# A change to a kernel

A Trainium2 kernel in raw Bass for eight cores. Each change is traced through the code before it is run; then its result is given, and at the end why.

## The inputs

From the reference program:

~~~python
D_MODEL = 1024
BATCH = 4
SEQ = 4096
DEPTH = 1
LRU_WIDTH = D_MODEL // 2
LRU_BLOCKS = 8
LRU_BLOCK_DIM = LRU_WIDTH // LRU_BLOCKS
CONV_WIDTH = 4
RG_C = 8.0
LRU_MIN_RAD = 0.9
LRU_MAX_RAD = 0.999
RET_HEADS = 8
RET_HEAD_DIM = 64
RET_WIDTH = RET_HEADS * RET_HEAD_DIM
CHUNK = 128
ROPE_BASE = 10000.0
D_FF = 4 * D_MODEL
EPS = 1e-6
IN_SPLITS = (LRU_WIDTH, LRU_WIDTH, RET_WIDTH, RET_WIDTH, RET_WIDTH, RET_WIDTH, D_MODEL, D_MODEL)
D_IN = sum(IN_SPLITS)
def setup_inputs(seed: int = 0) -> dict:
    key = jax.random.key(seed)
    ks = jax.random.split(key, 20)
    L = DEPTH
    def nrm(k, shape, fan_in):
        return jax.random.normal(k, shape, jnp.float32) * fan_in ** -0.5
    u = jax.random.uniform(ks[9], (L, LRU_WIDTH), jnp.float32)
    rad2 = u * (LRU_MAX_RAD ** 2 - LRU_MIN_RAD ** 2) + LRU_MIN_RAD ** 2
    a_real = 0.5 * jnp.log(rad2)
    lru_lambda = -jnp.log(jnp.expm1(-a_real))
    return {
        "x": jax.random.normal(ks[0], (BATCH, SEQ, D_MODEL), jnp.float32),
        "norm1_g": 1.0 + 0.05 * jax.random.normal(ks[1], (L, D_MODEL), jnp.float32),
        "w_in": nrm(ks[2], (L, D_MODEL, D_IN), D_MODEL),
        "conv_w": nrm(ks[3], (L, CONV_WIDTH, LRU_WIDTH), CONV_WIDTH),
        "conv_b": 0.02 * jax.random.normal(ks[4], (L, LRU_WIDTH), jnp.float32),
        "lru_wr": nrm(ks[5], (L, LRU_BLOCKS, LRU_BLOCK_DIM, LRU_BLOCK_DIM), LRU_BLOCK_DIM),
        "lru_br": 0.02 * jax.random.normal(ks[6], (L, LRU_BLOCKS, LRU_BLOCK_DIM), jnp.float32),
        "lru_wi": nrm(ks[7], (L, LRU_BLOCKS, LRU_BLOCK_DIM, LRU_BLOCK_DIM), LRU_BLOCK_DIM),
        "lru_bi": 0.02 * jax.random.normal(ks[8], (L, LRU_BLOCKS, LRU_BLOCK_DIM), jnp.float32),
        "lru_lambda": lru_lambda,
        "w_branch_a": nrm(ks[10], (L, LRU_WIDTH, D_MODEL), LRU_WIDTH),
        "w_branch_b": nrm(ks[11], (L, RET_WIDTH, D_MODEL), RET_WIDTH),
        "w_out": nrm(ks[12], (L, D_MODEL, D_MODEL), D_MODEL),
        "norm2_g": 1.0 + 0.05 * jax.random.normal(ks[13], (L, D_MODEL), jnp.float32),
        "w_ff1": nrm(ks[14], (L, D_MODEL, D_FF), D_MODEL),
        "w_ff2": nrm(ks[15], (L, D_FF, D_MODEL), D_FF),
        "norm_f_g": 1.0 + 0.05 * jax.random.normal(ks[16], (D_MODEL,), jnp.float32),
    }
~~~

## The kernel

This version passes the check below. Parts that the changes do not touch are left out, as marked.

~~~python
import contextlib
import math
import numpy as np
import concourse.bass as bass
import concourse.mybir as mybir
from concourse.bass_utils import run_bass_kernel_spmd
F32 = mybir.dt.float32
BF16 = mybir.dt.bfloat16
AF = mybir.ActivationFunctionType
ALU = mybir.AluOpType
AX = mybir.AxisListType
D = 1024
# ... lines 13 to 15 left out
T = 512
NST = TOK // T
NALL = 2 * NST
LAST = NALL - 1
# ... lines 20 to 25 left out
        self.sems = sems
        self.seen = {}
    def wait_ge(self, name, val):
        if self.seen.get(name, 0) < val:
            self.seen[name] = val
            self.e.wait_ge(self.sems[name], val)
def pe_walk(do):
    def stats(nm, st, *chunks):
        for c in chunks:
            do(nm, st, c)
# ... lines 36 to 56 stand in the diff
        do("k", st, 3)
        do("gate", st, 3)
# ... lines 59 to 71 stand in the diff
    do("gate", st, 1)
# ... lines 73 to 80 stand in the diff
    do("v", st, 3)
    do("tq", st, 0)
    do("ga", st, 0)
    do("ga", st, 1)
    do("sc", st, 0)
    do("ga", st, 2)
    do("ga", st, 3)
    do("tq", st, 1)
    for t in range(4):
# ... lines 90 to 117 stand in the diff
                do("n2", st, j - 1)
        if nx:
            do("xa", nx, 0)
# ... lines 121 to 153 left out
def build_nc():
    nc = bass.Bass("TRN2", target_bir_lowering=False)
    def din(name, shape, dt=F32):
        return nc.dram_tensor(name, list(shape), dt, kind="ExternalInput").ap()
# ... lines 158 to 164 left out
    def sb(name, shape, dt=F32):
# ... lines 166 to 168 left out
    def heads(ap):
        return ap.rearrange("p (h d) -> p h d", h=8)
# ... lines 171 to 184 left out
    v_t = [sb(f"v_t{t}", [128, T], BF16) for t in range(4)]
    kdm = [sb(f"kdm{i}", [128, T], BF16) for i in range(2)]
    sgr = [sb(f"sgr{t}", [128, T]) for t in range(4)]
    rt = [[sb(f"rt{i}", [128, T]) for i in range(2)], [sgr[2], sgr[3]]]
    xa_ext = [sb(f"xa_ext{j}", [128, T + 3]) for j in range(4)]
    rl = [sb(f"rl{i}", [128, T]) for i in range(2)]
    gg = [sb(f"gg{i}", [128, T]) for i in range(2)] + [sgr[0], sgr[1]]
    L4b = [sb(f"L4_{i}", [128, T]) for i in range(2)]
    R = sb("R", [128, 3840])
    Rb = R.bitcast(BF16)
    def deep(i):
        return hidf[:, i * T:(i + 1) * T]
# ... lines 197 to 207 left out
    kvt = R[:, 0:T].rearrange("p (j n) -> p j n", j=4)
    tmp2 = R[:, T:2 * T]
    sqr = R[:, 2 * T:3 * T]
# ... lines 211 to 213 left out
    scT = [Rb[:, (10 + 2 * i) * T:(12 + 2 * i) * T].rearrange("p (a j n) -> p a j n", a=2, j=4) for i in range(2)]
# ... lines 215 to 222 stand in the diff
    stbf = [sb(f"stbf{i}", [128, 4, 128], BF16) for i in range(2)]
# ... lines 224 to 244 left out
    PB = [nc.alloc_psum_tensor(f"psP{i}", [128, 512], F32).ap() for i in range(2)]
    FB = [nc.alloc_psum_tensor(f"psF{i}", [128, 512], F32).ap() for i in range(2)]
# ... lines 247 to 254 left out
    for kind, st, i in walk:
        if kind in ("n1", "n2", "nf"):
# ... lines 257 to 259 left out
    for st in range(NALL):
        if st <= NST:
            h_no["n1", st] = len(h_no)
        if st >= NST:
            if st < LAST:
# ... lines 265 to 267 left out
    for st in range(NALL):
# ... lines 269 to 275 stand in the diff
            rope_no[nm, st, t] = len(rope_no)
    def ropes_upto(st):
        return 4 * st + 4 if st < NST else 4 * NST + 8 * (st - NST) + 8
# ... lines 279 to 285 stand in the diff
        held[bank] = u
# ... lines 287 to 294 stand in the diff
        elif kind in ("gate", "sc"):
            fill("X", (kind, st, i))
            fill("Y", (kind, st, i))
        elif kind in ("pa", "pb"):
# ... lines 299 to 304 stand in the diff
        n, c = 4 * st + i, 4 * m + i
        if nm in ("q", "k"):
            return "d_rope", rope_no[u] + 1
        if nm == "v":
            return "a_v", n + 1
        if nm == "gr":
            return "d_gr", c + 1
        if nm == "xa":
# ... lines 313 to 318 stand in the diff
            return "d_kv", st + 1
# ... lines 320 to 323 left out
        if nm == "gate":
# ... lines 325 to 331 left out
        if nm in ("pa", "pb", "wo", "f2"):
# ... lines 333 to 338 left out
        return (tile, BLK[kind] + (i // 4 if kind in ("sa", "sb", "pa", "pb", "wo", "f1", "f2") else 0))
    def finished(kind, st, i):
        m = st - NST
        if kind in ("sa", "sb", "pa", "pb", "wo"):
# ... lines 343 to 350 left out
    for pos, (kind, st, i) in enumerate(walk):
        if kind in BLK:
# ... lines 353 to 360 left out
    for key in w_order:
        if key not in w_place:
            s = min(range(4), key=lambda s: w_end[in_slot[s]][0])
            w_loads.append((key[1], s, in_slot[s], w_end[in_slot[s]][1]))
# ... lines 365 to 371 stand in the diff
        part = "a" if c < 4 else "b" if c < 8 else "c"
        if st > NST + 1:
            return "l_ya" if c < 4 else "l_yb", 16 * (st - NST - 1)
        return f"l_x{part}{st % 2}", 16 * (st // 2 + 1)
# ... lines 376 to 382 stand in the diff
             + ["l_xa0", "l_xa1", "l_xb0", "l_xb1", "l_xc0", "l_xc1", "l_ya", "l_yb", "l_ca", "l_cb", "l_cs", "s_oa", "s_ob"]
             + [f"l_w{i}" for i in range(4)] + [f"l_i{i}" for i in range(4)] + [f"l_c{b}" for b in range(30)])
    stack = contextlib.ExitStack()
    with stack:
        sems = {n: stack.enter_context(nc.semaphore(n)) for n in names}
        block = stack.enter_context(nc.Block())
        @block.sync
        def _(sync):
            q = Queue(sync, sems)
            def load_x(st):
                b = st % 2
                if st >= 2:
                    q.wait_ge("a_sq", stat_no["n1", st - 2, 7] + 1)
                    q.wait_ge("d_h", 8 * h_no["n1", st - 2] + 8)
                sync.dma_start(out=xbuf[b][:, 0:4 * T], in_=x_d[st][:, 0:4 * T]).then_inc(sems[f"l_xa{b}"], 16)
                sync.dma_start(out=xbuf[b][:, 4 * T:8 * T],
                               in_=x_d[st][:, 4 * T:8 * T]).then_inc(sems[f"l_xb{b}"], 16)
# ... lines 400 to 433 left out
        def _(pe):
# ... lines 435 to 439 left out
            def bank(b, u):
                if prior[b, u] is not None:
# ... lines 442 to 450 stand in the diff
                    q.wait_ge("d_one", 1)
# ... lines 452 to 455 left out
            def by_channel(nm, st, i):
# ... lines 457 to 462 left out
                ins.then_inc(sems["pe_" + nm], 1)
            def by_token(nm, st, t):
# ... lines 465 to 470 left out
                ins.then_inc(sems["pe_" + nm], 1)
            def gate(st, j):
# ... lines 473 to 481 left out
            def kv_prefix(st):
                q.wait_ge("p_kdc", 4 * st + 4)
                q.wait_ge("a_v", 4 * st + 4)
# ... lines 485 to 539 left out
            def branch(nm, st, j):
                wab = weights(nm, st, j).rearrange("p (s c n) -> p s c n", s=2, c=4)
                cols = slice((j % 4) * 128, (j % 4 + 1) * 128)
                if nm == "pa":
                    q.wait_ge("p_ya", 4 * (st - NST) + 4)
                else:
                    q.wait_ge("a_yb", 4 * (st - NST) + 4)
# ... lines 547 to 550 left out
                ins.then_inc(sems["pe_" + nm], 1)
            def w_out(st, j):
                w3 = v3(weights("wo", st, j), 8)
                out = two(("wo", st, j))
                for c in range(8):
                    q.wait_ge("p_m", 8 * (st - NST) + c + 1)
# ... lines 557 to 567 left out
            def ffn2(st, z):
                w3 = v3(weights("f2", st, z), 32)
# ... lines 570 to 576 stand in the diff
                if part == 3:
                    ins.then_inc(sems["pe_f2"], 1)
            def do(kind, st, i):
                if kind in ("n1", "n2", "nf"):
                    stat(kind, st, i)
                elif kind in ("xa", "ga", "sa", "sb"):
# ... lines 583 to 607 left out
        def _(a):
            q = Queue(a, sems)
            held_set = [""]
            def tables(*names):
                if held_set[0] not in names:
                    held_set[0] = names[0]
                    a.preload_act_table_set(names[0])
            EXP, SQRT, LN, GELU = ("exp_and_others", "sqrt_and_others", "natural_log_exp_and_others",
                                   "gelu_apprx_tanh_and_others")
            def square(nm, st, c):
                k = stat_no[nm, st, c]
                if nm == "n1":
                    q.wait_ge(*x_in(st, c))
                else:
                    q.wait_ge("d_wo" if nm == "n2" else "d_f2", 8 * (st - NST) + c + 1)
                if k >= 3:
                    q.wait_ge("pe_st", k - 2)
                a.activation(out=sqb[:, k % 3, :], in_=xT[st % 2][:, c, :], func=AF.Square).then_inc(sems["a_sq"], 1)
            def norm(nm, st):
# ... lines 627 to 638 left out
                a.activation(out=rstd[w], in_=SB_, func=AF.Ln, bias=epsc, scale=1.0).then_inc(sems["a_ln"], 1)
                q.wait_ge("a_ln", i + 1)
                a.activation(out=rstd[w], in_=rstd[w], func=AF.Exp, scale=-0.5).then_inc(sems["a_rs"], 1)
            def xa(st, j):
                n = 4 * st + j
                q.wait_ge("pe_xa", n + 1)
# ... lines 645 to 657 stand in the diff
                if n == 0:
# ... lines 659 to 668 left out
                a.activation(out=lru(L2d, L22, st, j), in_=GX, func=AF.Tanh, bias=hbr[:, j:j + 1],
                             scale=0.5).then_inc(sems["a_tr"], 1)
# ... lines 671 to 674 left out
                elif j >= 2:
                    q.wait_ge("p_ya", 4 * m + j - 1)
                else:
                    q.wait_ge("pe_o", 4 * m)
                a.activation(out=lru(L3d, L32, st, j), in_=GY, func=AF.Tanh, bias=hbi[:, j:j + 1],
                             scale=0.5).then_inc(sems["a_ti"], 1)
            def decays(st, j):
                n = 4 * st + j
                L2, L4 = lru(L2d, L22, st, j), lru(L4d, L4b, st, j)
                q.wait_ge("a_tr", n + 1)
                if st > NST:
                    q.wait_ge("d_sc", n - 1)
                elif st > 0:
                    q.wait_ge("d_sc", n - 3)
                tables(EXP, LN)
                a.activation(out=L4, in_=L2, func=AF.Exp, bias=n4sp[:, j:j + 1],
                             scale=n4sp[:, j:j + 1]).then_inc(sems["a_a"], 1)
                a.activation(out=L2, in_=L2, func=AF.Exp, bias=n8sp[:, j:j + 1],
                             scale=n8sp[:, j:j + 1]).then_inc(sems["a_a2"], 1)
            def factor(st, j):
                n = 4 * st + j
                L2 = lru(L2d, L22, st, j)
                q.wait_ge("a_a2", n + 1)
                tables(SQRT)
                a.activation(out=L2, in_=L2, func=AF.Sqrt, bias=sixt, scale=-1.0 / 16.0).then_inc(sems["a_mu"], 1)
            def gelu(st, j):
                m = st - NST
                q.wait_ge("pe_ga", 4 * m + j + 1)
                if m > 0:
                    q.wait_ge("p_ya", 4 * m)
# ... lines 705 to 711 stand in the diff
                q.wait_ge("pe_gr", 4 * m + t + 1)
                q.wait_ge("p_rope", ropes_upto(st))
                if m > 0:
                    q.wait_ge("p_yb", 4 * m)
# ... lines 716 to 722 stand in the diff
                q.wait_ge("pe_tq", c + 1)
                if c >= 1:
                    q.wait_ge("pe_sc", c)
                if st > NST:
                    q.wait_ge("p_ya", 4 * (st - NST) + 4)
                a.copy(out=qTs, in_=pT[:, 0:4, :]).then_inc(sems["a_qt"], 1)
                a.copy(out=kTs, in_=pT[:, 4:8, :]).then_inc(sems["a_kt"], 1)
            def ret_square(st, t):
                c = 4 * (st - NST) + t
# ... lines 732 to 738 stand in the diff
                    q.wait_ge("pe_o", c - 1)
                a.copy(out=stbf[c % 2], in_=st32).then_inc(sems["a_stb"], 1)
            def ret_norm(st, t):
                c = 4 * (st - NST) + t
                q.wait_ge("d_rd", c + 1)
                tables(LN)
                a.activation(out=ssq, in_=ssq, func=AF.Ln, bias=epsc, scale=1.0 / 64.0).then_inc(sems["a_l2"], 1)
                q.wait_ge("a_l2", c + 1)
                a.activation(out=ssq, in_=ssq, func=AF.Exp, bias=lnq, scale=-0.5).then_inc(sems["a_e2"], 1)
            def ret_out(st, t):
                q.wait_ge("pe_ty", 4 * (st - NST) + t + 1)
# ... lines 750 to 771 stand in the diff
                part = slice(half * 4 * T, (half + 1) * 4 * T)
                a.dma_start(out=out_d[m][:, part],
                            in_=xbuf[st % 2][:, part]).then_inc(sems["s_ob" if half else "s_oa"], 16)
# ... lines 775 to 793 stand in the diff
                value(st, 2)
# ... lines 795 to 819 stand in the diff
                qk(st, 0)
                for j in range(4):
                    gelu(st, j)
# ... lines 823 to 865 stand in the diff
                nx = st + 1 if st < LAST else None
                for c in range(8):
                    square("n2", st, c)
                if nx:
                    xa(nx, 0)
# ... lines 871 to 912 left out
            a.activation(out=nsp, in_=lam, func=AF.Exp, scale=-1.0).then_inc(sems["a_sp"], 1)
            q.wait_ge("a_sp", 1)
            q.wait_ge("d_one", 5)
            a.activation(out=nsp, in_=nsp, func=AF.Ln, bias=onec, scale=1.0).then_inc(sems["a_sp"], 1)
# ... lines 917 to 930 left out
        def _(v):
            q = Queue(v, sems)
            def apply_h(nm, st, c):
# ... lines 934 to 947 left out
            def apply_out(st, c):
                q.wait_ge("a_rs", norm_no["nf", st] + 1)
                x = xT[st % 2][:, c, :]
                v.scalar_tensor_tensor(out=x, in0=x, scalar=gf[:, c:c + 1], in1=rstd[0], op0=ALU.mult,
                                       op1=ALU.mult).then_inc(sems["d_xf"], 1)
            def conv(st, j):
                n, xc = 4 * st + j, lru(xc4, xc2, st, j)
                q.wait_ge("a_xa", n + 1)
# ... lines 956 to 964 left out
                v.tensor_scalar(out=xc, in0=xa_ext[j][:, 0:T], scalar1=convw[:, j, 0:1], scalar2=convb[:, j:j + 1],
                                op0=ALU.mult, op1=ALU.add).then_inc(sems["d_cv"], 1)
                for k in range(1, 4):
                    q.wait_ge("d_cv", 4 * n + k)
                    v.scalar_tensor_tensor(out=xc, in0=xa_ext[j][:, k:k + T], scalar=convw[:, j, k:k + 1], in1=xc,
                                           op0=ALU.mult, op1=ALU.add).then_inc(sems["d_cv"], 1)
            def gated(st, j):
                L3 = lru(L3d, L32, st, j)
                q.wait_ge("a_ti", 4 * st + j + 1)
                v.scalar_tensor_tensor(out=L3, in0=L3, scalar=1.0, in1=lru(xc4, xc2, st, j), op0=ALU.add,
                                       op1=ALU.mult).then_inc(sems["d_u"], 1)
            def scan(st, j):
                n, L3 = 4 * st + j, lru(L3d, L32, st, j)
                q.wait_ge("p_um", n + 1)
                q.wait_ge("a_a", n + 1)
                if st > 0:
                    q.wait_ge("p_hs", n - 3)
                if st == NST:
                    q.wait_ge("d_flag", 1)
                v.tensor_tensor_scan(out=L3, data0=lru(L4d, L4b, st, j), data1=L3, initial=hstate[:, j:j + 1],
                                     op0=ALU.mult, op1=ALU.add).then_inc(sems["d_sc"], 1)
            def rope(nm, st, t):
# ... lines 987 to 993 stand in the diff
                q.wait_ge("pe_" + nm, 4 * (st if nm == "k" else st - NST) + t + 1)
# ... lines 995 to 999 left out
                v.tensor_tensor(out=heads(r1), in0=P3, in1=cs, op=ALU.mult).then_inc(sems["d_r1"], 1)
                v.tensor_tensor(out=heads(r2)[:, :, 0:32], in0=P3[:, :, 32:64], in1=s_lo,
                                op=ALU.mult).then_inc(sems["d_r1"], 1)
                v.tensor_tensor(out=heads(r2)[:, :, 32:64], in0=P3[:, :, 0:32], in1=s_hi,
                                op=ALU.mult).then_inc(sems["d_rope"], 1)
            def state_add(i, u):
                q.wait_ge("pe_kv", i + 1)
# ... lines 1007 to 1013 stand in the diff
# ... lines 1014 to 1019 left out
                v.tensor_tensor(out=st32, in0=st32, in1=kvt, op=ALU.add).then_inc(sems["d_st"], 1)
# ... lines 1021 to 1027 stand in the diff
                q.wait_ge("l_cb", 16)
                q.wait_ge("a_kt", c + 1)
                if st > NST:
                    q.wait_ge("p_ya", 4 * (st - NST) + 4)
# ... lines 1032 to 1040 left out
            def ret_sum(st, t):
                q.wait_ge("a_s2", 4 * (st - NST) + t + 1)
                v.tensor_reduce(out=ssq, in_=heads(sqr), op=ALU.add, axis=AX.X).then_inc(sems["d_rd"], 1)
            def ret_scale(st, t):
                c = 4 * (st - NST) + t
# ... lines 1046 to 1057 stand in the diff
                                       op1=ALU.mult).then_inc(sems["d_" + nm], 1)
# ... lines 1059 to 1065 stand in the diff
                    state_add(st - 1, ("kvp", st - 1, 0))
                rope("k", st, 0)
                conv(st, 1)
# ... lines 1069 to 1107 stand in the diff
                decayed_scores(st, 0)
# ... lines 1109 to 1119 left out
            def merge(st):
# ... lines 1121 to 1134 stand in the diff
                        apply_h("n1", nx, j)
            def ffn(st):
                nx = st + 1 if st < LAST else None
                for c in range(8):
                    apply_h("n2", st, c)
# ... lines 1140 to 1220 left out
        def _(p):
            q = Queue(p, sems)
            def load_x(st):
                b = st % 2
                q.wait_ge("s_oa", 16 * (st - 2 - NST + 1))
                p.dma_start(out=xbuf[b][:, 0:4 * T], in_=x_d[st][:, 0:4 * T]).then_inc(sems["l_ya"], 16)
                q.wait_ge("s_ob", 16 * (st - 2 - NST + 1))
                q.wait_ge("d_rope", ropes_upto(st - 2))
                p.dma_start(out=xbuf[b][:, 4 * T:XW], in_=x_d[st][:, 4 * T:XW]).then_inc(sems["l_yb"], 16)
            def conv_bf16(st, j):
# ... lines 1231 to 1242 left out
            def gated_in(st, j):
                n, L3 = 4 * st + j, lru(L3d, L32, st, j)
                q.wait_ge("d_u", n + 1)
                q.wait_ge("a_mu", n + 1)
                p.tensor_tensor(out=L3, in0=L3, in1=lru(L2d, L22, st, j), op=ALU.mult).then_inc(sems["p_um"], 1)
            def carry(st, j):
                q.wait_ge("d_sc", 4 * st + j + 1)
                p.tensor_copy(out=hstate[:, j:j + 1],
                              in_=lru(L3d, L32, st, j)[:, T - 1:T]).then_inc(sems["p_hs"], 1)
            def lru_out(st, j):
# ... lines 1253 to 1257 left out
                p.tensor_tensor(out=yaT[:, j, :], in0=gg[j], in1=lru(L3d, L32, st, j),
                                op=ALU.mult).then_inc(sems["p_ya"], 1)
            def rope(nm, st, t):
                i = rope_no[nm, st, t]
                r1, r2 = rt[i % 2]
                q.wait_ge("d_rope", i + 1)
                if st == NST and nm == "q":
                    q.wait_ge("pe_kv", NST)
                if st > NST:
                    q.wait_ge("pe_tq", 4 * (st - NST))
                if st > 0 and nm == "k":
                    q.wait_ge("p_kdc", 4 * (st - 1) + t + 1)
                p.tensor_tensor(out=(q_r if nm == "q" else k_r)[t], in0=r1, in1=r2,
                                op=ALU.add).then_inc(sems["p_rope"], 1)
# ... lines 1272 to 1284 left out
            def state_decay(st, t):
                c = 4 * (st - NST) + t
                q.wait_ge("d_st", NST + c)
                q.wait_ge("a_stb", c + 1)
                p.tensor_tensor(out=st32, in0=st32, in1=cdec.unsqueeze(2).broadcast_to([128, 4, 128]),
                                op=ALU.mult).then_inc(sems["p_st"], 1)
            def ret_gate(st, t):
# ... lines 1292 to 1296 left out
                p.tensor_tensor(out=ybt, in0=tmp2, in1=sgr[t], op=ALU.mult).then_inc(sems["p_yb"], 1)
            def merge_sum(st, j):
# ... lines 1299 to 1305 stand in the diff
                if u == 0:
                    q.wait_ge("pe_wo", 8 * (st - NST) + 8)
                    q.wait_ge("p_m", 8 * (st - NST) + 8)
                    q.wait_ge("p_ya", 4)
                p.tensor_tensor(out=hid[:, u, :], in0=rl[u % 2], in1=rl[u % 2], op=ALU.mult).then_inc(sems["p_hid"], 1)
            def prefix(st):
                conv_bf16(st, 0)
                rope("k", st, 0)
# ... lines 1314 to 1316 left out
                cast(3)
                conv_bf16(st, 1)
# ... lines 1319 to 1350 stand in the diff
                    carry(st, j)
                    lru_out(st, j)
                for t in range(4):
                    state_decay(st, t)
                    ret_gate(st, t)
# ... lines 1356 to 1365 stand in the diff
                nx = st + 1 if st < LAST else None
                for u in range(32):
                    hidden(st, u)
                    if st == NST and u in (0, 4, 8, 11, 14, 18, 22, 26):
                        cast(1)
# ... lines 1371 to 1406 left out
            def cast(count):
                for _i in range(count):
                    b = casts.pop(0)
                    p.dma_start(out=scr[b], in_=wblk[b]).then_inc(sems[f"l_c{b}"], 16)
# ... lines 1411 to 1484 left out
    for core in range(8):
# ... lines 1486 to 1503 left out
    for core in range(8):
# ... lines 1505 to 1508 left out
~~~

## The check

Each version is built for the chip and then run in the instruction-level simulator with its race detector on. The run must end, and the outputs must be finite and agree with the reference within bounds. A version can fail by a data race, a semaphore race, a deadlock, NaN or inf, wrong values, a read of memory that it has not written, or a refusal by the build. The simulator fills memory that was never written with NaN and refuses most reads of bytes that still belong to an earlier tile.

## Change 1, to the kernel above

~~~diff
--- before.py
+++ after.py
@@ -36,21 +36,20 @@
     stats("n1", 0, *range(8))
     for st in range(NST):
         do("xa", st, 0)
+        do("xa", st, 1)
         if st > 0:
             do("kvp", st - 1, 0)
         do("k", st, 0)
-        do("xa", st, 1)
         do("v", st, 0)
-        stats("n1", st + 1, 0, 1)
         do("xa", st, 2)
-        stats("n1", st + 1, 2, 3)
+        do("xa", st, 3)
         do("k", st, 1)
-        stats("n1", st + 1, 4, 5)
-        do("xa", st, 3)
+        stats("n1", st + 1, 0, 1, 2)
+        do("v", st, 1)
+        stats("n1", st + 1, 3, 4, 5)
+        do("k", st, 2)
         stats("n1", st + 1, 6, 7)
-        do("v", st, 1)
         do("gate", st, 0)
-        do("k", st, 2)
         do("gate", st, 1)
         do("v", st, 2)
         do("gate", st, 2)
@@ -59,13 +58,13 @@
         do("v", st, 3)
     st = NST
     do("xa", st, 0)
+    do("xa", st, 1)
     do("kvp", st - 1, 0)
     do("k", st, 0)
-    do("xa", st, 1)
     do("xa", st, 2)
-    do("k", st, 1)
     do("xa", st, 3)
     do("q", st, 0)
+    do("k", st, 1)
     do("v", st, 0)
     do("gate", st, 0)
     do("q", st, 1)
@@ -73,8 +72,8 @@
     do("v", st, 1)
     do("gate", st, 2)
     do("k", st, 2)
+    do("gate", st, 3)
     do("q", st, 2)
-    do("gate", st, 3)
     do("v", st, 2)
     do("k", st, 3)
     do("q", st, 3)
@@ -90,28 +89,44 @@
         do("gr", st, t)
     do("sc", st, 1)
     do("okv", st, 0)
+    do("sa", st, 0)
     do("tq", st, 2)
+    do("sa", st, 1)
     do("ty", st, 0)
     do("sc", st, 2)
+    do("sa", st, 2)
     do("okv", st, 1)
+    do("sa", st, 3)
     do("tq", st, 3)
+    do("sa", st, 4)
     do("ty", st, 1)
     do("sc", st, 3)
+    do("sa", st, 5)
     do("okv", st, 2)
+    do("sa", st, 6)
     do("ty", st, 2)
+    do("sa", st, 7)
     do("okv", st, 3)
+    do("sb", st, 0)
+    do("sb", st, 1)
     do("ty", st, 3)
+    do("sb", st, 2)
     for st in range(NST, NALL):
         nx = st + 1 if st < LAST else None
+        if st > NST:
+            for j in range(8):
+                do("sa", st, j)
+                if j == 0:
+                    do("nf", st - 1, 7)
+            for j in range(3):
+                do("sb", st, j)
         for j in range(8):
-            do("sa", st, j)
-            if j == 0 and st > NST:
-                do("nf", st - 1, 7)
-            do("sb", st, j)
             do("pa", st, j)
             do("pb", st, j)
-            if nx and j >= 5:
-                stats("n1", nx, *((0, 1, 2, 3), (4, 5), (6, 7))[j - 5])
+            if j < 5:
+                do("sb", st, j + 3)
+            if nx and j >= 4:
+                stats("n1", nx, 2 * j - 8, 2 * j - 7)
         for j in range(8):
             do("wo", st, j)
             if j >= 1:
@@ -215,8 +230,8 @@
     ybt = Rb[:, 14 * T:15 * T]
     stage = R[:, 0:1664]
     mT = hid[:, 0:8, :]
-    siga = [deep(4 + i) for i in range(2)]
-    sigb = [deep(6 + i) for i in range(2)]
+    siga = [deep(i) for i in (14, 15, 4, 5, 6, 7, 12, 13)]
+    sigb = [deep(i) for i in (8, 9, 10, 11)]
     kdp = q_r
     ssq = sb("ssq", [128, 8])
     st32 = sb("st32", [128, 4, 128])
@@ -269,7 +284,7 @@
         if st < NST:
             order = [("k", t) for t in range(4)]
         elif st == NST:
-            order = [("k", 0), ("k", 1), ("q", 0), ("q", 1), ("k", 2), ("q", 2), ("k", 3), ("q", 3)]
+            order = [(nm, t) for t in range(4) for nm in ("k", "q")]
         else:
             order = [("q", t) for t in range(4)] + [("k", t) for t in range(4)]
         for nm, t in order:
@@ -279,7 +294,7 @@
     bank_no = {}
     prior = {}
     held = {}
-    turns = {"P": 0, "F": 0}
+    turns = {"P": 0, "F": 0, "all": 0}
     def fill(bank, u):
         bank_no[u] = bank
         prior[bank, u] = held.get(bank)
@@ -287,8 +302,12 @@
     for kind, st, i in walk:
         if kind in ("q", "k", "v", "gr", "xa", "ga", "kvp", "sa", "sb", "okv"):
             for nm in (("o", "kv") if kind == "okv" else (kind,)):
-                fill(("P", turns["P"] % 2), (nm, st, i))
-                turns["P"] += 1
+                if st < NST or st == NST and (kind != "sb" or i < 3):
+                    fill((("P", 0), ("F", 0), ("P", 1), ("F", 1))[turns["all"] % 4], (nm, st, i))
+                    turns["all"] += 1
+                else:
+                    fill(("P", turns["P"] % 2), (nm, st, i))
+                    turns["P"] += 1
         elif kind in ("wo", "f1") or kind == "f2" and i % 4 == 0:
             fill(("F", turns["F"] % 2), (kind, st, i if kind != "f2" else i // 4))
             turns["F"] += 1
@@ -299,6 +318,9 @@
             fill("X" if kind == "pa" else "Y", (kind, st, i))
         elif kind in ("tq", "ty"):
             fill("T", (kind, st, i))
+    def psum(u):
+        b = bank_no[u]
+        return (PB if b[0] == "P" else FB)[b[1]]
     def evicted(bank, u):
         nm, st, i = u
         m = st - NST
@@ -313,6 +335,8 @@
             return "a_xa", n + 1
         if nm == "ga":
             return "a_gg", c + 1
+        if m == 0 and (nm == "sa" or nm == "sb" and i < 3):
+            return "a_raw", i + 1 if nm == "sa" else 8 + i + 1
         if nm in ("sa", "sb"):
             return "a_" + nm, 8 * m + i + 1
         if nm == "kvp":
@@ -365,7 +389,7 @@
             w_uses[s] += 1
             w_place[key] = (s, "l_w%d" % s, 16 * w_uses[s])
             in_slot[s] = key
-    CAST_REST = [2, 1, 5, 10, 6, 8, 11, 7, 9] + list(range(12, 30))
+    CAST_REST = [2, 1, 5, 6, 7, 8, 10, 9, 11] + list(range(12, 30))
     def h1(st):
         return H[st % 2] if st < NST else H[0]
     def x_in(st, c):
@@ -376,7 +400,7 @@
     names = (["pe_st", "pe_q", "pe_k", "pe_v", "pe_xa", "pe_ga", "pe_gr", "pe_gtr", "pe_gti", "pe_tq", "pe_sc",
               "pe_o", "pe_kv", "pe_ty", "pe_sa", "pe_sb", "pe_pa", "pe_pb", "pe_wo", "pe_f1", "pe_f2"]
              + ["a_sq", "a_ln", "a_rs", "a_xa", "a_gg", "a_v", "a_gr", "a_tr", "a_ti", "a_a", "a_a2", "a_mu",
-                "a_qt", "a_kt", "a_s2", "a_l2", "a_e2", "a_stb", "a_yb", "a_sa", "a_sb", "a_rl", "a_sp"]
+                "a_qt", "a_kt", "a_s2", "a_l2", "a_e2", "a_stb", "a_yb", "a_sa", "a_sb", "a_raw", "a_rl", "a_sp"]
              + ["d_one", "d_zero", "d_par", "d_h", "d_xf", "d_cv", "d_u", "d_sc", "d_flag", "d_r1", "d_rope", "d_gr",
                 "d_qd", "d_sct", "d_kv", "d_st", "d_rd", "d_t2", "d_pa", "d_pb", "d_wo", "d_f2"]
              + ["p_cst", "p_h", "p_xcb", "p_um", "p_hs", "p_ya", "p_rope", "p_kdc", "p_st", "p_yb", "p_m", "p_hid"]
@@ -442,9 +466,8 @@
                     name, val = evicted(b, prior[b, u])
                     q.wait_ge(name, val)
             def two(u):
-                b = bank_no[u]
-                bank(b, u)
-                return (PB if b[0] == "P" else FB)[b[1]]
+                bank(bank_no[u], u)
+                return psum(u)
             def stat(nm, st, c):
                 i, k = norm_no[nm, st], stat_no[nm, st, c]
                 if k == 0:
@@ -570,7 +593,7 @@
                 j, part = z // 4, z % 4
                 if part == 0:
                     two(("f2", st, j))
-                out = FB[bank_no["f2", st, j][1]]
+                out = psum(("f2", st, j))
                 for f in range(8 * part, 8 * part + 8):
                     q.wait_ge("p_hid", 32 * (st - NST) + f + 1)
                     ins = pe.matmul(out, lhsT=w3[:, f, :], rhs=hid[:, f, :], start=(f == 0), stop=(f == 31))
@@ -645,13 +668,13 @@
                 if st > 0:
                     q.wait_ge("d_cv", 4 * (n - 4) + 4)
                     q.wait_ge("p_h", n - 3)
-                a.copy(out=xa_ext[j][:, 3:T + 3], in_=PB[bank_no["xa", st, j][1]]).then_inc(sems["a_xa"], 1)
+                a.copy(out=xa_ext[j][:, 3:T + 3], in_=psum(("xa", st, j))).then_inc(sems["a_xa"], 1)
             def value(st, t):
                 n = 4 * st + t
                 q.wait_ge("pe_v", n + 1)
                 if st > 0:
                     q.wait_ge("pe_kv", st if st <= NST else NST + 4 * (st - 1 - NST) + t + 1)
-                a.copy(out=v_t[t], in_=PB[bank_no["v", st, t][1]]).then_inc(sems["a_v"], 1)
+                a.copy(out=v_t[t], in_=psum(("v", st, t))).then_inc(sems["a_v"], 1)
             def gates(st, j):
                 n, m = 4 * st + j, st - NST
                 q.wait_ge("pe_gtr", n + 1)
@@ -705,7 +728,7 @@
                     if j >= 2:
                         q.wait_ge("p_yb", 4 * m)
                 tables(GELU)
-                a.activation(out=gg[j], in_=PB[bank_no["ga", st, j][1]],
+                a.activation(out=gg[j], in_=psum(("ga", st, j)),
                              func=AF.Gelu_apprx_tanh).then_inc(sems["a_gg"], 1)
             def gr_tanh(st, t):
                 m = st - NST
@@ -716,7 +739,7 @@
                 if t < 2:
                     q.wait_ge("p_ya", 4 * m + 2 + t + 1)
                 tables(EXP, GELU)
-                a.activation(out=sgr[t], in_=PB[bank_no["gr", st, t][1]], func=AF.Tanh,
+                a.activation(out=sgr[t], in_=psum(("gr", st, t)), func=AF.Tanh,
                              scale=0.5).then_inc(sems["a_gr"], 1)
             def qk(st, t):
                 c = 4 * (st - NST) + t
@@ -732,7 +755,7 @@
                 q.wait_ge("pe_o", c + 1)
                 if c >= 1:
                     q.wait_ge("d_rd", c)
-                a.activation(out=sqr, in_=PB[bank_no["o", st, t][1]], func=AF.Square).then_inc(sems["a_s2"], 1)
+                a.activation(out=sqr, in_=psum(("o", st, t)), func=AF.Square).then_inc(sems["a_s2"], 1)
             def state_bf16(c):
                 q.wait_ge("d_st", NST + c)
                 if c >= 2:
@@ -750,22 +773,31 @@
                 if st > NST:
                     q.wait_ge("pe_pb", 8 * (st - NST))
                 a.copy(out=ybT[:, :, t * 128:(t + 1) * 128], in_=pT[:, 0:4, :]).then_inc(sems["a_yb"], 1)
+            def gate_place(nm, st, j):
+                if st == NST and (nm == "sa" or j < 3):
+                    q.wait_ge("p_ya", 4)
+                if nm == "sb" and j >= 4:
+                    q.wait_ge("p_m", 8 * (st - NST) + j - 3)
+                return siga[j] if nm == "sa" else sigb[j % 4]
+            def raw_gate(nm, st, j):
+                q.wait_ge("pe_" + nm, j + 1)
+                a.copy(out=gate_place(nm, st, j), in_=psum((nm, st, j))).then_inc(sems["a_raw"], 1)
+            def tanh_in_place(nm, st, j):
+                q.wait_ge("a_raw", j + 1 if nm == "sa" else 8 + j + 1)
+                g = gate_place(nm, st, j)
+                tables(EXP, GELU)
+                a.activation(out=g, in_=g, func=AF.Tanh, scale=0.5).then_inc(sems["a_" + nm], 1)
             def merge_gate(nm, st, j):
-                n = 8 * (st - NST) + j
-                q.wait_ge("pe_" + nm, n + 1)
-                if j < 2:
-                    q.wait_ge("p_ya", 4 * (st - NST) + 4)
-                if n >= 2:
-                    q.wait_ge("p_m", n - 1)
+                q.wait_ge("pe_" + nm, 8 * (st - NST) + j + 1)
+                g = gate_place(nm, st, j)
                 tables(EXP, GELU)
-                a.activation(out=(siga if nm == "sa" else sigb)[j % 2], in_=PB[bank_no[nm, st, j][1]], func=AF.Tanh,
-                             scale=0.5).then_inc(sems["a_" + nm], 1)
+                a.activation(out=g, in_=psum((nm, st, j)), func=AF.Tanh, scale=0.5).then_inc(sems["a_" + nm], 1)
             def relu(st, u):
                 n = 32 * (st - NST) + u
                 q.wait_ge("pe_f1", n + 1)
                 if n >= 2:
                     q.wait_ge("p_hid", n - 1)
-                a.activation(out=rl[u % 2], in_=FB[bank_no["f1", st, u][1]], func=AF.Relu).then_inc(sems["a_rl"], 1)
+                a.activation(out=rl[u % 2], in_=psum(("f1", st, u)), func=AF.Relu).then_inc(sems["a_rl"], 1)
             def store(st, half):
                 m = st - NST
                 q.wait_ge("d_xf", 8 * m + 4 * half + 4)
@@ -775,19 +807,30 @@
             def prefix(st):
                 nx = st + 1
                 xa(st, 0)
+                if st > 0:
+                    decays(st - 1, 0)
+                xa(st, 1)
+                if st > 0:
+                    decays(st - 1, 1)
+                value(st, 0)
                 square("n1", nx, 0)
+                if st > 0:
+                    decays(st - 1, 2)
+                xa(st, 2)
                 square("n1", nx, 1)
-                xa(st, 1)
+                if st > 0:
+                    decays(st - 1, 3)
                 square("n1", nx, 2)
-                value(st, 0)
+                if st > 0:
+                    for j in range(4):
+                        factor(st - 1, j)
+                xa(st, 3)
                 square("n1", nx, 3)
-                xa(st, 2)
                 square("n1", nx, 4)
                 square("n1", nx, 5)
-                xa(st, 3)
+                value(st, 1)
                 square("n1", nx, 6)
                 square("n1", nx, 7)
-                value(st, 1)
                 norm("n1", nx)
                 gates(st, 0)
                 gates(st, 1)
@@ -795,25 +838,27 @@
                 gates(st, 2)
                 gates(st, 3)
                 value(st, 3)
+            def first_main(st):
+                xa(st, 0)
+                decays(st - 1, 0)
+                decays(st - 1, 1)
+                xa(st, 1)
+                decays(st - 1, 2)
+                decays(st - 1, 3)
+                xa(st, 2)
                 for j in range(4):
-                    decays(st, j)
-                for j in range(4):
-                    factor(st, j)
-            def first_main(st):
-                for j in range(4):
-                    xa(st, j)
+                    factor(st - 1, j)
+                xa(st, 3)
                 state_bf16(0)
                 value(st, 0)
                 gates(st, 0)
                 gates(st, 1)
                 value(st, 1)
                 gates(st, 2)
-                decays(st, 0)
-                decays(st, 1)
                 gates(st, 3)
                 value(st, 2)
-                decays(st, 2)
-                decays(st, 3)
+                for j in range(4):
+                    decays(st, j)
                 value(st, 3)
                 for j in range(4):
                     factor(st, j)
@@ -823,43 +868,58 @@
                 qk(st, 1)
                 for t in range(4):
                     gr_tanh(st, t)
-                for t in range(4):
-                    ret_square(st, t)
-                    state_bf16(t + 1)
-                    ret_norm(st, t)
-                    if t < 2:
-                        qk(st, t + 2)
-                    ret_out(st, t)
+                ret_square(st, 0)
+                state_bf16(1)
+                ret_norm(st, 0)
+                raw_gate("sa", st, 0)
+                qk(st, 2)
+                raw_gate("sa", st, 1)
+                ret_out(st, 0)
+                raw_gate("sa", st, 2)
+                ret_square(st, 1)
+                state_bf16(2)
+                ret_norm(st, 1)
+                raw_gate("sa", st, 3)
+                qk(st, 3)
+                raw_gate("sa", st, 4)
+                ret_out(st, 1)
+                raw_gate("sa", st, 5)
+                ret_square(st, 2)
+                state_bf16(3)
+                ret_norm(st, 2)
+                raw_gate("sa", st, 6)
+                ret_out(st, 2)
+                raw_gate("sa", st, 7)
+                ret_square(st, 3)
+                state_bf16(4)
+                ret_norm(st, 3)
+                raw_gate("sb", st, 0)
+                raw_gate("sb", st, 1)
+                ret_out(st, 3)
+                raw_gate("sb", st, 2)
             def merge(st):
                 pv = st - 1 if st > NST else None
                 nx = st + 1 if st < LAST else None
                 if pv:
                     square("nf", pv, 7)
                     norm("nf", pv)
-                for j in range(5):
-                    merge_gate("sa", st, j)
-                    merge_gate("sb", st, j)
-                    if pv and j in (1, 2):
-                        store(pv, j - 1)
-                merge_gate("sa", st, 5)
-                if nx:
-                    square("n1", nx, 0)
-                merge_gate("sb", st, 5)
-                if nx:
-                    square("n1", nx, 1)
-                    square("n1", nx, 2)
-                    square("n1", nx, 3)
-                merge_gate("sa", st, 6)
-                if nx:
-                    square("n1", nx, 4)
-                merge_gate("sb", st, 6)
-                if nx:
-                    square("n1", nx, 5)
-                merge_gate("sa", st, 7)
+                    for j in range(8):
+                        merge_gate("sa", st, j)
+                        if j in (5, 7):
+                            store(pv, 0 if j == 5 else 1)
+                    for j in range(3):
+                        merge_gate("sb", st, j)
+                for j in range(8):
+                    if not pv:
+                        tanh_in_place("sa", st, j)
+                        if j < 3:
+                            tanh_in_place("sb", st, j)
+                    if j < 5:
+                        merge_gate("sb", st, j + 3)
+                    if nx and j >= 2:
+                        square("n1", nx, j - 2)
                 if nx:
                     square("n1", nx, 6)
-                merge_gate("sb", st, 7)
-                if nx:
                     square("n1", nx, 7)
                     norm("n1", nx)
             def ffn(st):
@@ -987,7 +1047,7 @@
                 u = (nm, st, t)
                 i = rope_no[u]
                 r1, r2 = rt[i % 2]
-                P3 = heads(PB[bank_no[u][1]])
+                P3 = heads(psum(u))
                 cs = cos_s[st % 2][:, t, :].unsqueeze(1).broadcast_to([128, 8, 64])
                 s_lo = sin_s[st % 2][:, t, 0:32].unsqueeze(1).broadcast_to([128, 8, 32])
                 s_hi = sin_s[st % 2][:, t, 32:64].unsqueeze(1).broadcast_to([128, 8, 32])
@@ -1007,7 +1067,7 @@
                 q.wait_ge("p_cst", 4)
                 if i >= NST + 4:
                     q.wait_ge("p_ya", 4 * ((i - NST) // 4) + 4)
-                v.tensor_tensor(out=kvt, in0=PB[bank_no[u][1]].rearrange("p (j n) -> p j n", j=4),
+                v.tensor_tensor(out=kvt, in0=psum(u).rearrange("p (j n) -> p j n", j=4),
                                 in1=maskbd.rearrange("p (j n) -> p j n", j=4),
                                 op=ALU.mult).then_inc(sems["d_kv"], 1)
                 q.wait_ge("d_kv", i + 1)
@@ -1021,7 +1081,7 @@
             def silu(st, t):
                 c = 4 * (st - NST) + t
                 q.wait_ge("a_gr", c + 1)
-                v.scalar_tensor_tensor(out=sgr[t], in0=sgr[t], scalar=1.0, in1=PB[bank_no["gr", st, t][1]],
+                v.scalar_tensor_tensor(out=sgr[t], in0=sgr[t], scalar=1.0, in1=psum(("gr", st, t)),
                                        op0=ALU.add, op1=ALU.mult).then_inc(sems["d_gr"], 1)
             def decayed_q(st, t):
                 c = 4 * (st - NST) + t
@@ -1046,12 +1106,12 @@
                 q.wait_ge("a_e2", c + 1)
                 if c >= 1:
                     q.wait_ge("p_yb", c)
-                v.tensor_tensor(out=heads(tmp2), in0=heads(PB[bank_no["o", st, t][1]]),
+                v.tensor_tensor(out=heads(tmp2), in0=heads(psum(("o", st, t))),
                                 in1=ssq.unsqueeze(2).broadcast_to([128, 8, 64]),
                                 op=ALU.mult).then_inc(sems["d_t2"], 1)
             def gated_branch(nm, st, j):
                 n = 8 * (st - NST) + j
-                s = (siga if nm == "pa" else sigb)[j % 2]
+                s = siga[j] if nm == "pa" else sigb[j % 4]
                 q.wait_ge("pe_" + nm, n + 1)
                 q.wait_ge("a_sa" if nm == "pa" else "a_sb", n + 1)
                 v.scalar_tensor_tensor(out=s, in0=s, scalar=1.0, in1=GX if nm == "pa" else GY, op0=ALU.add,
@@ -1059,7 +1119,7 @@
             def residual(nm, st, j):
                 q.wait_ge("pe_" + nm, 8 * (st - NST) + j + 1)
                 x = xT[st % 2][:, j, :]
-                v.tensor_tensor(out=x, in0=FB[bank_no[nm, st, j][1]], in1=x, op=ALU.add).then_inc(sems["d_" + nm], 1)
+                v.tensor_tensor(out=x, in0=psum((nm, st, j)), in1=x, op=ALU.add).then_inc(sems["d_" + nm], 1)
             def prefix(st):
                 conv(st, 0)
                 if st > 0:
@@ -1069,39 +1129,40 @@
                 conv(st, 2)
                 rope("k", st, 1)
                 conv(st, 3)
-                for c in range(4):
+                if st > 0:
+                    for j in range(4):
+                        scan(st - 1, j)
+                for c in range(8):
                     apply_h("n1", st + 1, c)
                 rope("k", st, 2)
                 gated(st, 0)
                 gated(st, 1)
-                for c in range(4, 8):
-                    apply_h("n1", st + 1, c)
                 rope("k", st, 3)
                 gated(st, 2)
                 gated(st, 3)
+            def first_main(st):
+                conv(st, 0)
+                rope("k", st, 0)
+                conv(st, 1)
+                conv(st, 2)
+                state_add(st - 1, ("kvp", st - 1, 0))
+                rope("q", st, 0)
+                conv(st, 3)
+                rope("k", st, 1)
                 for j in range(4):
-                    scan(st, j)
-            def first_main(st):
+                    scan(st - 1, j)
+                rope("q", st, 1)
+                gated(st, 0)
+                gated(st, 1)
+                rope("k", st, 2)
+                gated(st, 2)
+                rope("q", st, 2)
+                gated(st, 3)
+                rope("k", st, 3)
                 q.wait_ge("p_hs", 4 * NST)
                 v.tensor_scalar(out=hstate, in0=hstate, scalar1=flag, scalar2=None,
                                 op0=ALU.mult).then_inc(sems["d_flag"], 1)
-                conv(st, 0)
-                state_add(st - 1, ("kvp", st - 1, 0))
-                rope("k", st, 0)
-                conv(st, 1)
-                conv(st, 2)
-                rope("k", st, 1)
-                conv(st, 3)
-                rope("q", st, 0)
-                gated(st, 0)
-                rope("q", st, 1)
-                gated(st, 1)
-                rope("k", st, 2)
-                rope("q", st, 2)
-                gated(st, 2)
-                rope("k", st, 3)
                 rope("q", st, 3)
-                gated(st, 3)
                 for j in range(4):
                     scan(st, j)
                 decayed_q(st, 0)
@@ -1121,14 +1182,11 @@
                 pv = st - 1 if st > NST else None
                 nx = st + 1 if st < LAST else None
                 if pv:
-                    for c in range(4):
+                    for c in range(8):
                         apply_out(pv, c)
                 for j in range(8):
                     gated_branch("pa", st, j)
                     gated_branch("pb", st, j)
-                    if pv and j == 0:
-                        for c in range(4, 8):
-                            apply_out(pv, c)
                 for j in range(8):
                     residual("wo", st, j)
                     if nx:
@@ -1299,7 +1357,7 @@
                 n = 8 * (st - NST) + j
                 q.wait_ge("d_pa", n + 1)
                 q.wait_ge("d_pb", n + 1)
-                p.tensor_tensor(out=mT[:, j, :], in0=siga[j % 2], in1=sigb[j % 2],
+                p.tensor_tensor(out=mT[:, j, :], in0=siga[j], in1=sigb[j % 4],
                                 op=ALU.add).then_inc(sems["p_m"], 1)
             def hidden(st, u):
                 q.wait_ge("a_rl", 32 * (st - NST) + u + 1)
@@ -1319,32 +1377,42 @@
                 conv_bf16(st, 2)
                 rope("k", st, 1)
                 decayed_k(st, 1)
+                if st > 0:
+                    gated_in(st - 1, 0)
+                    gated_in(st - 1, 1)
                 conv_bf16(st, 3)
+                if st > 0:
+                    gated_in(st - 1, 2)
+                    gated_in(st - 1, 3)
+                    for j in range(4):
+                        carry(st - 1, j)
                 rope("k", st, 2)
                 decayed_k(st, 2)
                 rope("k", st, 3)
                 decayed_k(st, 3)
-                for j in range(4):
-                    gated_in(st, j)
-                for j in range(4):
-                    carry(st, j)
             def first_main(st):
                 conv_bf16(st, 0)
                 rope("k", st, 0)
+                cast(2)
                 conv_bf16(st, 1)
                 conv_bf16(st, 2)
+                rope("q", st, 0)
+                gated_in(st - 1, 0)
+                gated_in(st - 1, 1)
+                conv_bf16(st, 3)
                 rope("k", st, 1)
-                conv_bf16(st, 3)
-                cast(2)
-                rope("q", st, 0)
+                gated_in(st - 1, 2)
+                gated_in(st - 1, 3)
+                for j in range(4):
+                    carry(st - 1, j)
                 rope("q", st, 1)
                 rope("k", st, 2)
                 rope("q", st, 2)
                 rope("k", st, 3)
                 rope("q", st, 3)
+                cast(2)
                 for j in range(4):
                     gated_in(st, j)
-                cast(2)
                 decayed_k(st, 0)
                 decayed_k(st, 1)
                 for j in range(4):
@@ -1356,10 +1424,10 @@
                     if t < 2:
                         decayed_k(st, t + 2)
             def merge(st):
+                if NST < st < LAST:
+                    load_x(st + 1)
                 for j in range(8):
                     merge_sum(st, j)
-                    if j == 2 and NST < st < LAST:
-                        load_x(st + 1)
                     if st == NST and j in (0, 3, 6):
                         cast(1)
             def ffn(st):
~~~

### Trace

1. The hunks in order:
- `pe_walk`: reorders xa/k/v/stats/gate in the prefix and k/q/gate at NST. Puts sa 0..7 and sb 0..2 of NST among the retention units. In later merges all sa and sb 0..2 come first, then pa/pb j with sb j+3.
- `siga` becomes 8 slices of `hidf`, `sigb` 4; rope order at NST becomes k,q alternating.
- Banks: P0, F0, P1, F1 in turn for st<NST and for NST up to sb 2; helper `psum`; `evicted` gains `a_raw`.
- `CAST_REST` order; new semaphore `a_raw`.
- ACT: `gate_place`, `raw_gate`, `tanh_in_place`; decays/factor of st-1 move into prefix(st) and first_main; new retention and merge orders; store moves.
- DVE: scans of st-1 moved; gated_branch indices; apply_out order.
- Pool: gated_in/carry of st-1 moved; merge_sum indices; load_x moves to the start of merge.

2. Rope order. The list at NST is k0,q0,k1,q1,k2,q2,k3,q3. DVE first_main issues k0, q0, k1, q1, k2, q2, k3, q3, and Pool the same. PE issues k0, q0, k1, q1, k2, q2, k3, q3. `rope_no` therefore agrees with the counts of `d_rope` and `p_rope`.

3. Prefix pipeline, a middle trip st=2. ACT `decays(1, 0)` waits `d_sc` 4·1+0-3 = 1, which is scan(0,0), issued by DVE in prefix(1). The factors of st-1 precede xa(2,3) and need only `a_a2`. Pool `gated_in(1,0)` waits `a_mu` 5, which is met before xa(2,3). DVE scans follow conv(2,3), and Pool carries follow `gated_in(1,3)`; no cycle. Does square 3 stall? It waits for stat 0, which PE issues after xa 3 and k1; ACT has already copied xa 3. No. Scan(NST-1) reads `hstate` before the flag product, since `v.tensor_scalar(out=hstate...` waits `p_hs` 4·NST. Most of the waits of `gates` before it overwrites L2 and L3 are left out, so the gated_in/carry guard there cannot be checked; no verdict is built on it.

4. Four-bank rotation at NST. From kvp on: q0 takes kvp's bank (needs `d_kv`), k1 takes k0's, v0 takes xa2's, q1 takes xa3's, v1 takes q0's, k2 takes k1's, q2 takes v0's, v2 takes q1's. DVE reaches rope q1 after scan(NST-1), which needs Pool's gated_in 2 and 3, placed after Pool's rope k1; DVE's rope k1 is earlier. Closed.

5. Retention part at NST. The sequence is gr0..3, o0, kv0, sa0, sa1, sa2, o1, kv1, sa3, sa4, sa5, o2, kv2, sa6, sa7, o3, kv3, sb0, sb1, sb2. Each unit's prior is four back: sa2 needs o0 (`d_t2`, by name of the last reader; that return line is left out), kv1 needs sa0 (`a_raw` 1), sa3 needs sa1 (`a_raw` 2), kv2 needs sa3 (`a_raw` 4), sb1 needs sa7 (`a_raw` 8). Does ACT's order deadlock with PE's? PE's ty0 needs T freed by DVE's decayed_q 2, which needs qk 2, which ACT reaches after raw sa 0; PE issued sa 0 and tq 2 earlier. ty1 needs qk 3 after raw sa 3; sa 3 and tq 3 were issued. ty3 needs ret_norm 3, after raw sa 7, which PE issued before okv 3. No cycle is found.

6. `a_raw` counts: ACT issues sa 0..7, then sb 0, 1, 2, giving 1..11. `return "a_raw", i + 1 if nm == "sa" else 8 + i + 1` parses as a pair whose second item is the conditional, so the values match.

7. Who else owns `deep(4..15)`? The raw gates wait `p_ya` 4, after all four `lru_out`. For st>NST `gate_place` has no `p_ya` wait for sa; does that lose an order? ACT's `qk` has waited `p_ya`, `4 * (st - NST) + 4`, when st>NST. The previous st's `hid` is read by f2 matmuls before sa on PE; the Trainium skill's TensorE page says matmuls start and complete in program order, so `pe_sa` covers those reads. Closed.

8. load_x at the start of merge(st): it waits `s_oa`, `s_ob` 16·(st-NST), met by the stores of st-1 in ACT's merge(st) after sa 5 and sa 7. Those need `pe_sa` and `d_xf`, neither of which needs Pool's later work. No deadlock.

9. Merge at NST, counts of `a_sa` and `a_sb`. ACT runs, for `not pv`:
 `tanh_in_place("sa", st, j)`, `if j < 3: tanh_in_place("sb", st, j)`, `if j < 5: merge_gate("sb", st, j + 3)`.
 - j=0: sa0 (a_sa 1), sb0 (a_sb 1), sb3 (a_sb 2)
 - j=1: sa1 (a_sa 2), sb1 (a_sb 3), sb4 (a_sb 4)
 - j=2: sa2 (a_sa 3), sb2 (a_sb 5), sb5 (a_sb 6)
 - j=3: sa3, sb6 (a_sb 7); j=4: sa4, sb7 (a_sb 8).
 Both functions increment `sems["a_" + nm]`, so sb's increments arrive in the order 0,3,1,4,2,5,6,7.

10. The consumer on DVE: `q.wait_ge("a_sa" if nm == "pa" else "a_sb", n + 1)`, with n = j at m=0. For pb 1 it waits `a_sb` 2. That value is reached by sb 3, before sb 1's tanh has run. Is another wait before pb 1 late enough? DVE's pa 1 waits `a_sa` 2, which is sa1, the ACT instruction directly ahead of sb1's tanh. `pe_pb` 2 comes from a matmul that depends on `a_yb`, weights and Y freed by `d_pb` 1. PE's sb4 is issued after pb1. None of these follows tanh sb1.

11. Consequence: `tanh_in_place("sb", NST, 1)` reads and writes `sigb[1]` = deep(9) while DVE's `scalar_tensor_tensor(out=s, in0=s, ...)` for pb 1 reads and writes the same bytes, and nothing orders them. For pb 2 the wait is `a_sb` 3 (sb1's tanh), yet sb2's is the 5th; pa 2 waits only for sa2, just ahead of it. Again unordered. pb 3 waits 4, after sb3 (2), so it is safe; pb 4 waits 5, after sb4 (4); pb 5 waits 6, exact.

12. Could a deadlock come first at this point? ACT's sb4 waits `p_m` 1, which needs pa0, pb0 and `a_sa` 1, `a_sb` 1, all earlier. sb 5 waits `p_m` 2, which needs pb1; it can run at `a_sb` 2. The PSUM waits for sb3 (`a_sb` 4, really the 2nd) and sb4 (5, really the 4th) are late: the next user of sb3's bank P0 is sb5, whose PE issue needs `a_sb` 4 (sb4), available once PE has issued sb4. sb6 in P1 needs `a_sb` 5 (sb2), which ACT runs before it waits on sb5. No cycle.

13. For st>NST sb 0..7 are issued in plain order, so the counts there are right. The fault is confined to the merge of NST, where every schedule leaves `sigb[1]` and `sigb[2]` unordered between ACT and DVE. All increments of `a_sb` come from ACT in one order, so it is not two increments competing for one wait; the wait simply names too small a count. Wrong values could also result, but the race detector meets the unordered accesses first. The forecast is a data race on `sigb[1]`.

Verdict before the run: it fails with a data race (chance of passing: 4 in 100).

### Result

The version failed with a data race.

~~~text
RaceCondition: Single-core race (core 0)
READ(sb_hid) without proper synchronization with prior op WRITE(sb_hid) which is Activation instruction #245, but this READ is only synchronized with Activation instructions through #244.
Prior Instruction I-7248 : ACT Activation out=[dt.float32@sb_hid_set+4608:[[8192, 128], [1, 512]]] in=[dt.float32@sb_hid_set+4608:[[8192, 128], [1, 512]], 0, 0.5, 0] func=ActivationFunctionType.Tanh  update:S[a_sb]++1
Current Instruction I-9110 : DVE TensorScalarPtr out=[dt.float32@sb_hid_set+4608:[[8192, 128], [1, 512]]] in=[dt.float32@sb_hid_set+4608:[[8192, 128], [1, 512]], 1, dt.float32@psY_set:[[512, 128], [1, 512]]] op0=AluOpType.add reverse0=False op1=AluOpType.mult reverse1=False apply_transpose=False is_tensor_scalar_addr=False is_scalar_tensor_tensor=True is_tensor_tensor_scan=False negate_second_output=False  update:S[d_pb]++1
~~~

## Trying a fix

Steps 9 to 11 found this fault: offset 4608 is 9·512, hence `sigb[1]`; I-7248 is the Tanh of sb 1, I-9110 is pb 1. Of Activation instructions, the read is ordered only through #244, not #245. Issuing sb 0 to 7 in order mends every `a_sb` count, `evicted` included.

~~~diff
--- before.py
+++ after.py
@@ -913,6 +913,7 @@
                     if not pv:
                         tanh_in_place("sa", st, j)
-                        if j < 3:
-                            tanh_in_place("sb", st, j)
+                        if j == 0:
+                            for i in range(3):
+                                tanh_in_place("sb", st, i)
                     if j < 5:
                         merge_gate("sb", st, j + 3)
~~~

ACT now raises `a_sb` for sb 0, 1, 2, 3, then 4 to 7, so pb j's wait for j+1 is exact. The three early tanhs need only `a_raw` 9 to 11, already issued, so no cycle appears. Gate sb 4 still waits for `p_m` 1, which needs only earlier gates. The remaining risk is a hidden second fault in the moved casts, weight loads or cross-step LRU work, whose lines are partly left out. Chance of passing: 77 in 100.

The patched version passed the check.

The run confirms that no race, deadlock or wrong value remains in the simulator; the patched version was not run on a chip. The patch cures the fault, and the split into raw copies and in-place tanhs stays. It gives up a little of the interleaving: the tanhs of sb 1 and 2 now stand ahead of `merge_gate` for sb 3 and of the tanh of sa 1. No other place needs mending.

## Why change 1 failed

The rule comes from the code: a wait for `n + 1` covers unit n only if the increment of unit n is among the first n + 1, because a semaphore counts completions and does not say which unit made them. For every unit to be covered, the increments must arrive in index order, unless something else orders the accesses; pb 3 and pb 4 were covered even in the broken order. Before the change, `merge_gate` alone raised `a_sb`, for sb 0 to 7 in order. The Trainium skill's architecture page calls unsynchronised concurrent access a real hazard, so on a chip the DVE could read raw or half-written gates too (not run).

The trace in hindsight. The forecast was right. Steps 9 and 10 decided it: the increment order 0,3,1,4,2,5,6,7 against pb 1's wait for 2, with pa 1 reaching only sa 1. A recount bears this out; the bank chains of step 5 also hold, but they do not order pb 1 after the tanh of sb 1.

The result settles the pair on `sigb[1]`. The second pair of step 11, pb 2 waiting for 3 while sb 2 was fifth, is not in the message; the patched version lacks it, since sb 2 is third there. Step 3 left the guard of `gates` open and step 5 leaned on an unprinted `d_t2` return; the pass in the simulator reports nothing against either.

To carry over. When a change splits one series of activations between two functions that increment the same semaphore, list the increments in issue order and compare each with the index that the consumer's `n + 1` wait assumes.
